# A change to a kernel

A Trainium2 kernel in raw Bass. Each change is traced through the code before it is run; then its result is given, and at the end why.

## The inputs

From the reference program:

~~~python
D_MODEL = 1024
BATCH = 1
SEQ = 256
DEPTH = 2
GRID_W = 64
N_MEM = 256
HEAD_DIM = 64
N_MIX_HEADS = D_MODEL // HEAD_DIM
ML_HEADS = (3 * N_MIX_HEADS) // 8
NA_HEADS = (N_MIX_HEADS - ML_HEADS) // 2
GLA_HEADS = N_MIX_HEADS - ML_HEADS - NA_HEADS
ML_DIM = ML_HEADS * HEAD_DIM
NA_DIM = NA_HEADS * HEAD_DIM
GLA_DK = HEAD_DIM // 2
GLA_KDIM = GLA_HEADS * GLA_DK
GLA_VDIM = GLA_HEADS * HEAD_DIM
D_MIX = ML_DIM + NA_DIM + GLA_VDIM
GLA_RANK = 16
GLA_TAU = 16.0
NA_KH_MAX = 8
NA_KW = 16
ML_CHUNK = 128
GLA_CHUNK = 64
X_HEADS = 4
X_HEAD_DIM = D_MODEL // X_HEADS
D_FF = ((8 * D_MODEL // 3 + 127) // 128) * 128
EPS = 1e-6
IN_SIZES = (ML_DIM, ML_DIM, ML_DIM, ML_DIM, 4 * ML_HEADS,
            NA_DIM, NA_DIM, NA_DIM,
            GLA_KDIM, GLA_KDIM, GLA_VDIM, GLA_VDIM, 2 * GLA_RANK)
IN_COLS = sum(IN_SIZES)
kernel_name = 'hybrid_mlstm_natten_gla_encoder'
~~~

The reference program's inputs, by name, type and shape:

~~~text
x: float32 [1, 256, 1024]
mem: float32 [1, 256, 1024]
mix_norm_g: float32 [2, 1024]
w_in: float32 [2, 1024, 3512]
ml_conv_w: float32 [2, 3, 768]
ml_conv_b: float32 [2, 768]
ml_gate_b: float32 [2, 4, 6]
ml_norm_g: float32 [2, 384]
na_rpb: float32 [2, 5, 15, 31]
gla_a_w2: float32 [2, 2, 16, 160]
gla_a_b: float32 [2, 2, 160]
gla_norm_g: float32 [2, 320]
w_out: float32 [2, 1024, 1024]
xattn_norm_g: float32 [2, 1024]
mem_norm_g: float32 [2, 1024]
w_xq: float32 [2, 1024, 1024]
w_xk: float32 [2, 1024, 1024]
w_xv: float32 [2, 1024, 1024]
w_xo: float32 [2, 1024, 1024]
ffn_norm_g: float32 [2, 1024]
w_up: float32 [2, 1024, 5632]
ffn_conv_w: float32 [2, 3, 2816]
ffn_conv_b: float32 [2, 2816]
w_down: float32 [2, 2816, 1024]
final_norm_g: float32 [1024]
~~~

## The kernel

This version passes the check below. Parts that the changes do not touch are left out, as marked.

~~~python
from contextlib import ExitStack
import concourse.bass as bass
from concourse import mybir
F32 = mybir.dt.float32
F32R = mybir.dt.float32r
ALU = mybir.AluOpType
ACT = mybir.ActivationFunctionType
AX = mybir.AxisListType
P = 128
DM, T, DEPTH = 1024, 256, 2
GW, DH = 64, 64
MLH, NAH, GLH = 6, 5, 5
# ... lines 13 to 18 stand in the diff
KEYS_AT = (0, 8, 24, 32)
XH, XD = 4, 256
FF = 2816
# ... lines 22 to 90 left out
def layer_events(l):
    j = []
    def job(name, bank, unit=None, at=l):
        j.append(((at, name), bank, unit and (at, unit)))
# ... lines 95 to 103 left out
        job("xk1", 0, "xk1")
    job("gq", 1, "gq")
    job("mix", 6, "mix")
    job("qk0", 7, "qk0")
    job("nqk4", 0, "nqk4")
    job("gp", 1)
    job("z0", 2)
    job("z1", 3)
    job("qk1", 4, "qk1")
    job("qk2", 5, "qk2")
    if l == 0:
        for i in range(4):
            job(f"mt_{i}", i)
    tm("v", (7, 6))
# ... lines 118 to 129 left out
    for h in range(NAH + 2):
# ... lines 131 to 135 left out
        if h < NAH and h % 2 == 0:
            for n in range(h, min(h + 2, NAH)):
                job(f"nas{n}", n % 2)
        if h == 0:
            tm("gg", (7, 6))
        for i in NA_FILL[l][h]:
            if i % 2:
# ... lines 143 to 149 stand in the diff
    used("xv0a")
    job("xv0_0", 0)
    for i in range(4):
        job(f"go{i}", 2 + i)
# ... lines 154 to 184 left out
for _l in range(1, DEPTH):
# ... lines 186 to 188 left out
NA_K = range(3, 6)
XATTN = (("xq", 0), ("xq", 1), ("xq", 2), ("xs", 0), ("xs", 1), ("xq_begun", 3), ("xs", 2), ("xq", 3), ("xt", 0), ("xt", 1),
         ("xt", 2), ("xs", 3), ("xo_", 0), ("xo_", 1), ("xt", 3), ("xo_", 2), ("xo_", 3))
def layer_drains(l):
    s, v = [], []
    s += ["xk1"] if l else []
    s += ["gq", "mix", "nqk4", "z0", "z1"]
    v += ["qk0", "gp", "qk1", "qk2", "gt"]
    if l == 0:
        s += [f"mt_{i}" for i in range(4)]
    s += ["v0", "v1"]
    for h in range(MLH):
        v += [f"mlb{h}", f"mls{h}"]
# ... lines 202 to 206 left out
    for h in range(NAH + 2):
# ... lines 208 to 211 left out
        s += [f"xk{i // 2}" for i in NA_FILL[l][h] if i % 2]
        if h < NAH and h % 2 == 0:
            v += [f"nas{n}" for n in range(h, min(h + 2, NAH))]
# ... lines 215 to 221 stand in the diff
    s += ["xs0", "xs1", "xs2", "xs3"]
    v += ["xq0", "xq1", "xq2", "xq3", "xt0", "xt1", "xt2", "xt3"]
    v += ["xw00", "xw01", "xw10", "xw11"]
    s = [(l, n) for n in s]
    s += [(l + 1, "xk0")] if l + 1 < DEPTH else []
# ... lines 227 to 235 left out
DRAIN = {}
for _e, _names in zip("AD", ([x for l in range(DEPTH) for x in layer_drains(l)[i]] for i in range(2))):
    for _i, _n in enumerate(_names):
        DRAIN[_n] = (_e, _i + 1)
# ... lines 240 to 250 left out
R_CW, R_CB, R_GB = 40, 58, 64
# ... lines 252 to 257 left out
def build(nc, a, out):
    with ExitStack() as ctx:
        def sb(name, shape, dt=F32):
            return ctx.enter_context(nc.sbuf_tensor(name, shape, dt))
        def sem(name):
            return ctx.enter_context(nc.semaphore(name))
# ... lines 264 to 272 left out
        gsplit = sb("gsplit", [P, T], F32R)
        ones = sb("ones", [P, T])
        mlm = sb("mlm", [P, 2, T])
# ... lines 276 to 282 stand in the diff
        with ExitStack() as early:
            xql = early.enter_context(nc.sbuf_tensor("xql", [P, KT * T + HALF], F32R))
        with ExitStack() as early:
            early.enter_context(nc.sbuf_tensor("queries_keys", [P, 6 * T], F32))
# ... lines 287 to 290 left out
        with ExitStack() as mixer:
# ... lines 292 to 294 left out
            gv = mixer.enter_context(nc.sbuf_tensor("gv", [P, TT, GV], F32))
# ... lines 296 to 301 left out
        gq = sb("gq", [P, 2, T])
        gk = sb("gk", [P, 2, T])
        gaT = sb("gaT", [P, T])
# ... lines 305 to 309 left out
        gsb = sb("gsb", [24, T])
# ... lines 311 to 319 left out
        bt = sb("bt", [P, 2, NAH * GR, KW])
        ident = sb("ident", [P, P])
        perm = sb("perm", [24, 2, 64])
        unit_row = sb("unit_row", [P, 64], F32R)
        win = sb("win", [P, 2, KW])
# ... lines 325 to 355 left out
        gI, gF, gE, gB, gA = (carve(T, at=3072 + i * T)[0:64, :] for i in range(5))
        hraw = carve(TT, 2, MLH, DH + 1, at=4352)
        zs = carve(4, T)
# ... lines 359 to 362 left out
        b2 = carve(4, T)
        b4 = carve(4, T)
        b3 = carve(4, T)
        ktx = carve(2, TT, P)
        kty = carve(2, TT, 32)
        at = carve(GLH, 2, TT, LG)
# ... lines 369 to 376 left out
        mtm = xk[:].rearrange("p a b -> p (a b)").rearrange("p (t c) -> p t c", t=TT)
# ... lines 378 to 396 left out
        te_done = sem("te_done")
        mix_lo_ready = sem("mix_lo_ready")
        squared = sem("squared")
        drained = {"A": sem("drained_act"), "D": sem("drained_dve")}
        const_ready = sem("const_ready")
        tok_in = [sem(f"tok_in{t}") for t in range(TT)]
        mem_in = sem("mem_in")
        prm_in = sem("prm_in")
        gate_in = sem("gate_in")
# ... lines 406 to 412 left out
        xlo_ready = drained["L"] = sem("xlo_ready")
# ... lines 414 to 425 left out
        bias_ready = sem("bias_ready")
        np_ready = sem("np_ready")
        npn_ready = sem("npn_ready")
        na_hi_ready = sem("na_hi_ready")
        zb_ready = sem("zb_ready")
        zl_ready = sem("zl_ready")
# ... lines 432 to 437 stand in the diff
        xk_hi_ready = sem("xk_hi_ready")
        xk_lo_ready = sem("xk_lo_ready")
        xv_hi_ready = sem("xv_hi_ready")
# ... lines 441 to 453 left out
        def is_filled(eng, l, name):
            eng.wait_ge(te_done, DONE[l, name])
        def is_used(eng, l, unit):
            eng.wait_ge(te_done, USED[l, unit])
        def is_drained(eng, l, name):
            e, i = DRAIN[l, name]
            eng.wait_ge(drained[e], i)
# ... lines 461 to 478 left out
        def _(sp):
            for t in range(TT):
                sp.dma_start(h[:, t, :], a["x"][t * P:(t + 1) * P, :]).then_inc(tok_in[t], 16)
            def load(gu):
                if gu >= RING:
                    sp.wait_ge(lo_done, gu - RING + 1)
                (l, _), m, k0, nk, cols = UNITS[gu]
                dst = raw[:, gu % RING, 0:SIZE[gu]].rearrange("p (k n) -> p k n", k=nk)
                if m == "w_few":
                    sp.dma_start(dst, a[m][l, cols[0][0] // P]).then_inc(landed[gu % RING], 16)
# ... lines 489 to 491 left out
                for c, n in cols:
                    sp.dma_start(dst[:, :, o:o + n], src[:, c:c + n].rearrange("(k p) n -> p k n", p=P)).then_inc(landed[gu % RING], 16)
                    o += n
            def load_gates(l):
# ... lines 496 to 503 stand in the diff
                    sp.dma_start(pcols[:], a["params"]).then_inc(prm_in, 16)
                if name == "nqk4" and l == 0:
                    sp.wait_ge(const_ready, 3)
                    load_gates(0)
                    for t in range(TT):
                        sp.dma_start(mtm[:, t, :], a["mem"][t * P:(t + 1) * P, :]).then_inc(mem_in, 16)
                if name == "nq":
                    if l:
                        sp.wait_ge(mixed_ready, l)
                    sp.dma_start(bt[:].rearrange("p a b c -> p (a b c)"), a["na_bias"][l]).then_inc(bt_in, 16)
                if name == ("xk2" if l else "xk0") and UNITS[gu - 1][0] == (l, "ggb"):
                    is_drained(sp, l, "nv1")
                    for b in range(4):
                        for r in range(GR):
                            o = GW * (r % 2) + KEYS_AT[b]
                            sp.dma_start(nav4[KW * r:KW * r + KW, b, :], nav[o:o + KW, r // 2, :]).then_inc(nav_in, 16)
                if name == "gva" and l + 1 < DEPTH:
                    is_filled(sp, l, "z1")
                    is_drained(sp, l, "mix")
                    load_gates(l + 1)
                load(gu)
            lo_is(sp, DEPTH - 1, "mem", KT - 1)
            hi_is(sp, DEPTH - 1, "mem", KT - 1)
            sp.dma_start(gfin, bass.AP(a["final_norm_g"].tensor, 0, [[0, P], [1, DM]])).then_inc(gfin_in, 16)
            for t, n, by, count in ((0, 0, 0, 1), (0, 1, 0, 2), (1, 1, 1, 1)):
                c = slice(512 * n, 512 * n + 512)
                sp.wait_ge(fin_ready[by], count)
                sp.dma_start(out[t * P:(t + 1) * P, c], tmb[:, t, c]).then_inc(stored, 16)
            sp.wait_ge(stored, 16 * 2 * TT)
        @block.gpsimd
        def _(pool):
# ... lines 535 to 570 left out
            for q, u in ((above, 0), (below, 1)):
                sel(win[q, u, :], ALU.is_ge, NEG, 3, [[4, KW]], -1)
                sel(win[q, u, :], ALU.is_ge, NEG, 60, [[-4, KW]], 1)
            sel(win[above, 1, 0:16], ALU.is_ge, NEG, -29, [[4, 16]], -1)
            sel(win[above, 1, :], ALU.is_ge, NEG, 92, [[-4, KW]], 1)
            sel(bdm[:], ALU.is_ge, 0.0, 0, [[-32, 4], [0, DH]], 1)
# ... lines 577 to 582 stand in the diff
            pe.wait_ge(const_ready, 2)
            def keep_clock(n, bank):
                for _ in range(n):
                    mm(bank[:, 0:P], ident[:], ident[:], start=True, stop=True)
            keep_clock(12, ps[BANK[0, "qk0"]])
            turns = [0]
            for l in range(DEPTH):
                def bank(name, *shape):
                    return bank_of(l, name, *shape)
                def free(name, at=l):
                    prev = before(at, name)
                    if prev:
                        is_drained(pe, *prev)
# ... lines 596 to 606 left out
                def fm_blocks(name, group, blocks, fresh=False, at=l, stepped=False):
# ... lines 608 to 622 left out
                    if blocks[-1][2] == KT and blocks[-1][0] == WCOLS[UNIT[u]] // P - 1:
                        last.then_inc(te_done, 1)
                def fm_alternating(name, group, fresh, ks=range(KT)):
# ... lines 626 to 637 left out
                    if ks[-1] == KT - 1:
                        last.then_inc(te_done, 1)
                def fm_unit(name, group, fresh=False, stepped=False):
                    fm_blocks(name, group, [(f, 0, KT) for f in range(WCOLS[UNIT[l, name]] // P)], fresh, stepped=stepped)
                def input_is(group, kk):
                    if group == "mx" and kk in NA_K:
                        is_drained(pe, l, f"nao{kk - 3}")
                    if group != "mx" or kk in MIXED_K:
                        lo_is(pe, l, group, kk)
                def tm_half(unit, half, names, n, group, fresh=False, tokens=(0, 1), ks=range(4), first=0, ends=3):
                    have((l, unit + half))
                    hi, lo = weights((l, unit + half), 4)
                    for t in tokens:
# ... lines 651 to 661 left out
                        if (half == "b" or t == TT - 1) and k == ends:
                            last.then_inc(te_done, 1)
                def tm_alternating(unit, names, n, group, fresh):
# ... lines 665 to 675 left out
                    last.then_inc(te_done, 1)
# ... lines 677 to 684 left out
                def turn_tokens(group, t):
                    turns[0] += 1
                    pe.wait_ge(xn_ready, turns[0])
                    for i in range(4):
                        for k in (i, i + 4):
                            last = nc.tensor.transpose(turned_bank(l, group, k)[:, t * P:(t + 1) * P], tmb[:, t, k * P:(k + 1) * P], ident[:])
                        if t == TT - 1:
                            last.then_inc(te_done, 1)
# ... lines 693 to 702 left out
                fm_unit("gq", "n1", True)
                fm_unit("mix", "n1")
                fm_unit("qk0", "n1")
                fm_unit("nqk4", "n1")
# ... lines 707 to 721 stand in the diff
                if l == 0:
                    pe.wait_ge(memn_ready, TT)
                    for i in range(4):
                        free(f"mt_{i}")
# ... lines 726 to 730 left out
                        last.then_inc(te_done, 1)
# ... lines 732 to 737 left out
                last.then_inc(te_done, 1)
                def decay_rows(hh):
# ... lines 740 to 744 left out
                    last.then_inc(te_done, 1)
                def ml_output(g):
                    is_drained(pe, l, f"mls{g}")
# ... lines 748 to 754 left out
                    last.then_inc(te_done, 1)
                for hh in range(MLH + 1):
# ... lines 757 to 762 left out
                    if hh < MLH and hh % 2 == 0:
# ... lines 764 to 766 left out
                        for jt in range(TT):
                            for x in range(2):
# ... lines 769 to 771 left out
                                if jt:
                                    last.then_inc(te_done, 1)
                    if hh < MLH:
                        fill(ML_FILL[hh])
                is_drained(pe, l, "nk")
                for hh in range(NAH + 2):
                    if hh in NA_OUT:
                        p = NA_OUT.index(hh)
                        is_drained(pe, l, f"nat{NA_PAIRS[p][-1]}")
                        free(f"nao{p}")
                        if p == 0:
                            pe.wait_ge(nav_in, 16 * 4 * GR * (l + 1))
# ... lines 784 to 788 left out
                        last.then_inc(te_done, 1)
                    if 1 <= hh <= NAH:
                        g = hh - 1
                        pe.wait_ge(npn_ready, NAH * l + g + 1)
# ... lines 793 to 795 left out
                        last.then_inc(te_done, 1)
                    if hh < NAH and hh % 2 == 0:
                        both = range(hh, min(hh + 2, NAH))
                        for n in both:
                            free(f"nas{n}")
                        for b in range(4):
                            for n in both:
# ... lines 803 to 805 left out
                                if b == 3:
                                    last.then_inc(te_done, 1)
# ... lines 808 to 822 left out
                last.then_inc(te_done, 1)
                for d in range(2):
                    for t in range(TT):
                        last = nc.tensor.transpose(bank("kt1", 4, P)[:, 2 * d + t, 0:32], b4[0:32, d * 2 + 1, t * P:(t + 1) * P], ident[0:32, 0:32])
# ... lines 827 to 841 stand in the diff
                def rows(c):
                    return slice(64 * (c % 2), 64 * (c % 2) + 64)
                def cols(c):
                    return slice(c * LG, c * LG + LG)
                def kv_wide(i, n, d, c):
                    return mm(bank(f"kv{i}", 2, T)[:, n, :], ktx[rows(c), d, c // 2, :], gv[rows(c), c // 2, 0:256],
# ... lines 848 to 850 left out
                kv_wide(0, 1, 0, 2).then_inc(te_done, 1)
                kv_wide(1, 1, 1, 3).then_inc(te_done, 1)
                kv_wide(2, 0, 1, 2)
                kv_wide(3, 0, 1, 1)
                for n in range(3):
                    for i, (d, c) in ((2, ((0, 0), (0, 2), (1, 2))[n]), (3, ((0, 1), (1, 3), (1, 1))[n])):
                        last = mm(bank(f"kv{i}")[0:32, 256 + n * 64:320 + n * 64], kty[rows(c), d, c // 2, :], gv[rows(c), c // 2, 256:320],
                                  start=True, stop=True, skip_group_check=True)
                        if n == 2:
                            last.then_inc(te_done, 1)
# ... lines 861 to 867 stand in the diff
                carried = [(d, c, c if d == 0 else NCH - 1 - c) for d in range(2) for c in ((1, 2, 3), (0, 1, 2))[d]]
                begun = set()
                for d, c, n in carried:
                    mm(bank(f"go{c}")[rows(c), 0:256], b2[:, 2 * d, cols(c)], st[:, d, n - 1, 0:256],
                       start=c not in begun, stop=False, skip_group_check=True)
                    begun.add(c)
# ... lines 874 to 886 stand in the diff
                pe.wait_ge(mixed_ready, l + 1)
                for i in range(4):
                    free(f"mx_{i}")
# ... lines 890 to 894 left out
                    last.then_inc(te_done, 1)
# ... lines 896 to 906 left out
                for kind, hh in XATTN:
# ... lines 908 to 913 left out
                    elif kind == "xs":
                        pe.wait_ge(xk_lo_ready, 2 * l + hh // 2 + 1)
                        is_drained(pe, l, f"xq{hh}")
# ... lines 917 to 928 left out
                    else:
                        pe.wait_ge(xv_lo_ready, TT * (l + 1))
                        is_drained(pe, l, f"xt{hh}")
# ... lines 932 to 937 left out
                    last.then_inc(te_done, 1)
# ... lines 939 to 978 left out
        def _(act):
# ... lines 980 to 985 left out
            def drain(ins):
                ins.then_inc(drained["A"], 1)
# ... lines 988 to 996 left out
            def square_all(src, t):
                link(A(tmb[:, t, :], src[:, t, :], ACT.Square, accum_out=ss[:, t, 0:1]))
                A(rt[:, t:t + 1], ss[:, t, 0:1], ACT.Sqrt, scale=1.0 / DM, bias=eps[:, :]).then_inc(rstd_ready, 1)
            nhi = [0]
            def hi_upto(l, unit):
                while nhi[0] <= UNIT[l, unit]:
# ... lines 1003 to 1006 left out
                    A(weight(whi, gu), raw[:, gu % RING, 0:SIZE[gu]], ACT.Copy).then_inc(hi_done, 1)
# ... lines 1008 to 1013 left out
            A(rt[:, 1:2], ss[:, 1, 0:1], ACT.Sqrt, scale=1.0 / DM, bias=eps[:, :]).then_inc(rstd_ready, 1)
            for l in range(DEPTH):
                pcol = pcols[:, l, :]
                def bank(name, *shape):
                    return bank_of(l, name, *shape)
# ... lines 1019 to 1027 left out
                def memory_hi(group, at, ks):
                    for k in ks:
                        A(PAIR[group][0][:, k, :], memT[:, k, :], ACT.Copy, scale=pcols[:, at, R_MN + k:R_MN + k + 1]).then_inc(xhi_ready, 1)
                def take_xk(at, j):
                    is_filled(act, at, f"xk{j}")
                    drain(A(xk[:, 2 * j:2 * j + 2, :], bank_of(at, f"xk{j}", 2, T), ACT.Copy))
                def take(nm):
# ... lines 1035 to 1037 left out
                    if nm == "gk":
                        drain(A(gk[:, 0, :], b2T[:, 0, :], ACT.Copy))
                    elif nm == "nq":
                        A(by_column(naq[:, 0, :]), by_row(b2T[:, 0, :]), ACT.Copy, scale=DH ** -0.5)
                        drain(A(by_column(naq[:, 1, :]), by_row(b2T[:, 1, :]), ACT.Copy, scale=DH ** -0.5))
                    elif nm == "nk":
                        drain(A(nak[:, 0:2, :], b2T, ACT.Copy))
                    elif nm[0] == "o":
                        drain(A(eo[:, int(nm[-1]), :], b[:, 0:ML], ACT.Tanh, scale=0.5))
                    elif nm[:2] == "gg":
                        t = int(nm[-1])
                        A(gg[:, t, :], b[:, 0:GV], ACT.Copy)
                        drain(A(eg[:, t, :], b[:, 0:GV], ACT.Tanh, scale=0.5))
                    else:
                        drain(A((nav if nm[:2] == "nv" else gv)[:, int(nm[-1]), :], b[:, 0:GV], ACT.Copy))
# ... lines 1053 to 1056 left out
                else:
                    for t, n in ((0, 0), (0, 1), (1, 0)):
                        is_drained(act, l - 1, f"fd_{2 * n + t}")
                        square(t, n)
                    split_hi("mix")
                    is_drained(act, l - 1, "fd_3")
# ... lines 1063 to 1065 left out
                    take_xk(l, 1)
                split_hi("qk0")
                act.wait_ge(const_ready, 4)
# ... lines 1069 to 1078 stand in the diff
                        j = 2 * i + f
# ... lines 1080 to 1093 stand in the diff
                A(by_column(naq[0:64, 2, :]), by_row(b[0:64, 0:T]), ACT.Copy, scale=DH ** -0.5)
                drain(A(nak[0:64, 2, :], b[64:128, 0:T], ACT.Copy))
                if l:
                    split_hi("va")
                act.wait_ge(const_ready, 5)
                for z in range(2):
                    is_filled(act, l, f"z{z}")
                    for d in range(2):
                        last = A(zs[:, 2 * d + z, :], bank(f"z{z}", 2, T)[:, d, :], ACT.Identity,
                                 bias=pcol[:, R_GB + 2 * d + z:R_GB + 2 * d + z + 1])
                    drain(last)
                split_hi("va")
                act.wait_ge(gates_ready, l + 1)
                A(gE[:, :], gE[:, :], ACT.Exp)
                act.wait_ge(zb_ready, l + 1)
                link(A(zb, zb, ACT.Exp))
                conv(1)
                split_hi("vb")
                A(gE[:, :], gE[:, :], ACT.Ln, bias=ones[0:64, 0:1]).then_inc(gln_ready, 1)
                A(zb, zb, ACT.Ln, bias=ones[:, 0:1]).then_inc(zl_ready, 1)
                conv(2)
                if l == 0:
                    for i in range(4):
                        is_filled(act, l, f"mt_{i}")
                        drain(A(memT[:, 2 * i:2 * i + 2, :], bank(f"mt_{i}", 2, T), ACT.Copy))
                for i in range(3):
                    if i == 1:
                        split_hi("nq")
                    is_drained(act, l, f"qk{i}")
                    A(qe[:, 2 * i:2 * i + 2, :], qk[:, 2 * i:2 * i + 2, :], ACT.Tanh, scale=0.5).then_inc(tanh_ready, 1)
                for t in range(TT):
                    is_filled(act, l, f"v{t}")
                    drain(A(mv[:, t, :, 0:DH], bank(f"v{t}")[:, 0:ML].rearrange("p (h d) -> p h d", d=DH), ACT.Copy))
                split_hi("nk")
                is_drained(act, l, "gt")
# ... lines 1129 to 1132 left out
                for hh in range(MLH + 1):
                    if hh < MLH:
                        is_drained(act, l, f"mlb{hh}")
                        A(E[:, hh % 2, :], E[:, hh % 2, :], ACT.Exp).then_inc(e_ready, 1)
                    if hh:
                        g = hh - 1
                        is_filled(act, l, f"mlo{g}")
                        drain(A(hraw[:, :, :, g, :], bank(f"mlo{g}")[:, 0:260].rearrange("p (t d e) -> p t d e", t=TT, d=2), ACT.Copy))
                    if hh < MLH:
                        for i, nm in enumerate(ML_FILL[hh]):
                            if i < len(ahead[hh]):
                                split_hi(ahead[hh][i])
                            if hh == MLH - 1 and i == 0:
                                act.wait_ge(bc_ready, l + 1)
                                is_drained(act, l, f"mls{hh}")
                                A(b1[:], zc, ACT.Exp, scale=1.0 / 16).then_inc(eb_ready, 1)
                                A(b3[:], zc, ACT.Exp, scale=-1.0 / 16).then_inc(eb_ready, 1)
                            take(nm)
                split_hi("xk2" if l else "xk0")
                for hh in range(NAH + 2):
                    if hh in NA_OUT:
# ... lines 1154 to 1156 left out
                        A(by_row(yna_hi[r, p, :]), by_column(bank(f"nao{p}")[r, 0:T]), ACT.Copy).then_inc(na_hi_ready, 1)
                    if 1 <= hh <= NAH:
                        is_filled(act, l, f"nat{hh - 1}")
                        drain(A(npt[:, (hh - 1) % 2], bank(f"nat{hh - 1}", 4, P)[:, 0:2, :], ACT.Copy))
                    if hh < NAH and hh % 2 == 0:
                        for n in range(hh, min(hh + 2, NAH)):
                            is_drained(act, l, f"nas{n}")
                            for u in range(2):
                                last = A(np_[:, n % 2, u, :], np_[:, n % 2, u, :], ACT.Exp, scale=-1.0,
                                         bias=nmax[:, 2 * n + u:2 * n + u + 1], accum_out=nsum[:, 2 * n + u:2 * n + u + 1])
# ... lines 1167 to 1226 left out
                def soft(hh):
                    act.wait_ge(xmax_ready, XH * l + hh + 1)
                    for t in range(TT):
                        last = A(xp[:, hh, t, :], bank(f"xs{hh}", TT, T)[:, t, :], ACT.Exp,
                                 bias=nmax[:, 2 * hh + t:2 * hh + t + 1], accum_out=nsum[:, 2 * hh + t:2 * hh + t + 1])
# ... lines 1232 to 1311 left out
        def _(dve):
            V = nc.vector
            ts, tt, stt = V.tensor_scalar, V.tensor_tensor, V.scalar_tensor_tensor
# ... lines 1315 to 1323 left out
            def drain(ins):
                ins.then_inc(drained["D"], 1)
# ... lines 1326 to 1336 left out
            def lo_upto(l, unit):
                while nlo[0] <= UNIT[l, unit]:
# ... lines 1339 to 1345 left out
                    tt(weight(wlo, gu), raw[:, gu % RING, 0:SIZE[gu]], weight(whi, gu), ALU.subtract).then_inc(lo_done, 1)
                    nlo[0] += 1
            for l in range(DEPTH):
                pcol = pcols[:, l, :]
                def bank(name, *shape):
                    return bank_of(l, name, *shape)
                def split_lo(unit):
                    lo_upto(l, unit)
# ... lines 1354 to 1366 left out
                def added(name, n, t):
                    is_filled(dve, l, f"{name}{n}{t}")
                    hh = h[:, t, n * 512:(n + 1) * 512]
                    drain(tt(hh, hh, bank(f"{name}{n}{t}"), ALU.add))
                if l == 0:
                    dve.wait_ge(tok_in[1], 16)
                    V.tensor_tensor_reduce(tmb[:, 1, :], h[:, 1, :], h[:, 1, :], 1.0, 0.0, ALU.mult, ALU.add, ss[:, 1, 0:1]).then_inc(squared, 1)
                    for t in range(TT):
                        dve.wait_ge(tok_in[t], 16)
                        normed(t)
                    dve.wait_ge(prm_in, 16)
# ... lines 1378 to 1389 stand in the diff
                    b = bank(f"qk{i}", 2, T)
                    for f in range(2):
                        j = 2 * i + f
                        ins = stt(y[:, f, 1:T], b[:, f, 0:T - 1], pcol[:, R_CW + j:R_CW + j + 1], y[:, f, 1:T], ALU.mult, ALU.add)
                    link(ins)
                    for f in range(2):
                        j = 2 * i + f
                        ins = stt(y[:, f, 0:T - 1], b[:, f, 1:T], pcol[:, R_CW + 12 + j:R_CW + 13 + j], y[:, f, 0:T - 1], ALU.mult, ALU.add)
                    drain(ins)
                conv(0)
# ... lines 1400 to 1406 stand in the diff
                    split_lo("va")
                is_drained(dve, l, "z1")
                stt(zb, zs[:], -1.0, zs[:], ALU.mult, ALU.min).then_inc(zb_ready, 1)
                split_lo("va")
                conv(1)
                split_lo("vb")
                dve.wait_ge(gln_ready, l + 1)
                link(stt(gF[:, :], gF[:, :], 0.0, gE[:, :], ALU.min, ALU.subtract))
                V.tensor_tensor_scan(gB[0:32, :], ones[0:32, :], gF[0:32, :], 0.0, ALU.mult, ALU.add)
                link(V.tensor_tensor_scan(gB[32:64, ::-1], ones[32:64, :], gF[32:64, ::-1], 0.0, ALU.mult, ALU.add))
                link(tt(gI[:, :], gI[:, :], gB[:, :], ALU.subtract))
# ... lines 1418 to 1422 left out
                tt(gsplit[64:128, :], gA[:, :], gsplit[0:64, :], ALU.subtract).then_inc(scan_ready, 1)
                conv(2)
                for i in range(3):
                    dve.wait_ge(tanh_ready, 3 * l + i + 1)
                    y = qk[:, 2 * i:2 * i + 2, :]
                    stt(y, qe[:, 2 * i:2 * i + 2, :], 1.0, y, ALU.add, ALU.mult).then_inc(qk_ready, 1)
                split_lo("nq")
                is_filled(dve, l, "gt")
                drain(V.tensor_copy(gt[:].rearrange("p t k c -> p (t k) c"), bank("gt", 4, P)[:, :, 0:64]))
                is_drained(dve, l, "gt")
                def decayed():
                    dve.wait_ge(eb_ready, 2 * l + 2)
                    is_drained(dve, l, "gk")
# ... lines 1436 to 1445 left out
                def heads_sum(a, b):
                    is_drained(dve, l, f"mlo{b - 1}")
# ... lines 1448 to 1458 left out
                for hh in range(MLH):
# ... lines 1460 to 1467 left out
                    drain(stt(e[:, 512:768], nb[:, 1, :], aj(1, 1), mlm[:, 1, :], ALU.add, ALU.min))
# ... lines 1469 to 1477 left out
                    drain(stt(w[:, 512:768], s[:, 1, :], sc, e[:, 512:768], ALU.mult, ALU.mult))
                    split_lo(ahead[hh])
                    if hh == 0:
                        dve.wait_ge(zl_ready, l + 1)
                        link(stt(zs[:], zs[:], 0.0, zb, ALU.min, ALU.subtract))
                    if hh == 1:
                        la = zs[:].rearrange("p a b -> p (a b)")
                        bc = tmb[:, 1, :]
                        V.tensor_tensor_scan(bc[:, 0:512], reset[:], la[:, 0:512], 0.0, ALU.mult, ALU.add)
# ... lines 1487 to 1494 stand in the diff
                heads_sum(MLH - 1, MLH)
                def head_squares(v, squares, n, nh):
                    link(tt(squares, v, v, ALU.mult))
                    V.reduce_sum(hs[:, n:n + 2 * nh].rearrange("p (t h) -> p t h", t=TT), squares, AX.X).then_inc(hsum_ready, 1)
# ... lines 1499 to 1509 left out
                def shares_of(g):
                    dve.wait_ge(np_ready, NAH * l + g + 1)
# ... lines 1512 to 1515 left out
                def heads_lo(p):
                    dve.wait_ge(na_hi_ready, 3 * l + p + 1)
                    r = slice(0, 64 * len(NA_PAIRS[p]))
                    drain(tt(by_row(yna_lo[r, p, :]), by_column(bank(f"nao{p}")[r, 0:T]), by_row(yna_hi[r, p, :]), ALU.subtract))
                for hh in range(NAH + 2):
                    if hh < NAH and hh % 2 == 0:
                        if hh == 0:
                            dve.wait_ge(bias_ready, l + 1)
                        for n in range(hh, min(hh + 2, NAH)):
# ... lines 1525 to 1529 left out
                            drain(last)
# ... lines 1531 to 1547 left out
                    if hh == 4:
                        shares_of(4)
                        split_lo("xv0a")
                    if hh == 5:
                        heads_lo(1)
                is_filled(dve, l, "kt0")
                drain(V.tensor_copy(ktx[:].rearrange("p a b c -> p (a b c)"), bank("kt0")))
# ... lines 1555 to 1561 stand in the diff
                                  glm[:].rearrange("p a b c -> p (a b c)"), ALU.mult)
                    drain(last)
                split_lo("xv0b")
                for i in range(4):
                    is_filled(dve, l, f"kv{i}")
# ... lines 1567 to 1576 left out
                dve.sem_inc(drained["D"], 4)
# ... lines 1578 to 1590 left out
                is_drained(dve, l, "go3")
# ... lines 1592 to 1612 left out
                def keys_lo(i):
                    dve.wait_ge(xk_hi_ready, 2 * l + i + 1)
                    ks = slice(4 * i, 4 * i + 4)
                    tt(xlo[:, ks, :], xk[:, ks, :], xhi[:, ks, :], ALU.subtract).then_inc(xk_lo_ready, 1)
                def queries_lo(i):
                    dve.wait_ge(xq_hi_ready, 4 * l + i + 1)
                    ks = slice(2 * i, 2 * i + 2)
                    drain(stt(xq_lo[:, ks, :], bank(f"xq{i}", 2, T), XD ** -0.5, xq_hi[:, ks, :], ALU.mult, ALU.subtract))
                def most(hh):
                    is_filled(dve, l, f"xs{hh}")
                    V.tensor_reduce(nmax[:, 2 * hh:2 * hh + 2], bank(f"xs{hh}", TT, T), AX.X, ALU.max, negate=True).then_inc(xmax_ready, 1)
# ... lines 1624 to 1774 left out
~~~

## The check

Each version is built for the chip and then run in the instruction-level simulator with its race detector on. The run must end, and the outputs must be finite and agree with the reference within bounds. A version can fail by a data race, a semaphore race, a deadlock, NaN or inf, wrong values, a read of memory that it has not written, or a refusal by the build. The simulator fills memory that was never written with NaN and refuses most reads of bytes that still belong to an earlier tile.

## Change 1, to the kernel above

~~~diff
--- before.py
+++ after.py
@@ -13,6 +13,7 @@
 ML, NA, GK, GV = MLH * DH, NAH * DH, GLH * 32, GLH * DH
 TT, KT = T // P, DM // P
 RANK, LG = 16, 64
+GATE_ROWS = ((0, 32), (64, 96))
 NCH = T // LG
 GR = T // GW
 QC, KW = 16, 32
@@ -143,7 +144,7 @@
                 job(f"xk{i // 2}", (7, 6)[i // 2 % 2], f"xk{i // 2}")
     job("kt0", 5)
     job("kt1", 7)
-    for i in range(4):
+    for i in (1, 2, 3, 0):
         job(f"ga{i}", i)
     for i in range(4):
         job(f"kv{i}", 4 + i)
@@ -215,7 +216,7 @@
         if h in NA_OUT[:2]:
             v.append(f"nao{NA_OUT.index(h)}")
     v += ["kt0", "kt1", "nao2"]
-    v += [f"ga{i}" for i in range(4)] + [f"kv{i}" for i in range(4)]
+    v += [f"ga{i}" for i in (1, 2, 3, 0)] + [f"kv{i}" for i in range(4)]
     s += ["xv0_0"] + [f"go{i}" for i in range(4)] + ["xv0_1"]
     v += ["wo00", "wo01", "wo10", "wo11"]
     s += ["xv1_0", "xv1_1"]
@@ -276,7 +277,7 @@
         glm = sb("glm", [P, 2, TT, LG])
         bdm = sb("bdm", [P, 4, DH])
         reset = sb("reset", [P, 2 * T])
-        w2 = sb("w2", [P, 2, 256])
+        w2 = sb("w2", [P, P])
         with ExitStack() as early:
             qk = early.enter_context(nc.sbuf_tensor("qk", [P, 6, T], F32))
             naq = early.enter_context(nc.sbuf_tensor("naq", [P, 3, T], F32))
@@ -432,6 +433,7 @@
         bc_ready = sem("bc_ready")
         eb_ready = sem("eb_ready")
         qd_ready = sem("qd_ready")
+        at_ready = sem("at_ready")
         state_ready = sem("state_ready")
         hsum_ready = sem("hsum_ready")
         hroot_ready = sem("hroot_ready")
@@ -496,8 +498,10 @@
                 sp.dma_start(gbias[:, :], a["ml_gate_b"][l:l + 1].rearrange("o g k -> (o g k)").rearrange("(g k) -> g k", k=1)
                              ).then_inc(gate_in, 16)
                 for z in range(2):
-                    sp.dma_start(w2[96 + RANK * z:96 + RANK * (z + 1), z, 0:GK],
-                                 a["gla_a_w2"][l:l + 1, z].rearrange("o r k -> (o r) k")).then_inc(gate_in, 16)
+                    for d in range(2):
+                        r, n = GATE_ROWS[z][d] + RANK * d, min(P, GK - P * z)
+                        sp.dma_start(w2[r:r + RANK, 0:n],
+                                     a["gla_a_w2"][l:l + 1, d, :, P * z:P * z + n].rearrange("o r k -> (o r) k")).then_inc(gate_in, 16)
             for gu in range(U):
                 l, name = UNITS[gu][0]
                 if name == "mix" and l == 0:
@@ -577,6 +581,10 @@
             sel(bdm[:], ALU.is_ge, 0.0, 31, [[32, 4], [0, DH]], -1)
             step(g.memset(reset[:].rearrange("p (c n) -> p c n", n=LG)[:, :, 0:1], 0.0))
             pool.sem_inc(const_ready, 1)
+            for l in range(DEPTH):
+                pool.wait_ge(drained["D"], DRAIN[l, "ga0"][1])
+                both = [at[:, :, d].rearrange("p h a b -> p h (a b)") for d in range(2)]
+                g.tensor_tensor(both[0], both[0], both[1], ALU.add).then_inc(at_ready, 1)
         @block.tensor
         def _(pe):
             mm = nc.tensor.matmul
@@ -707,15 +715,16 @@
                 pe.wait_ge(const_ready, 5)
                 free("gp")
                 is_drained(pe, l, "mix")
-                mm(bank("gp")[0:64, 0:T], perm[:, 0, :], gsb[:, :], start=True, stop=True)
-                mm(bank("gp")[0:64, T:2 * T], perm[:, 1, :], gsb[:, :], start=True, stop=True).then_inc(te_done, 1)
+                mm(bank("gp")[0:64, 0:T], perm[:, 0, :], gsb[:, :], start=True, stop=True, skip_group_check=True)
+                mm(bank("gp")[64:P, 0:T], perm[:, 1, :], gsb[:, :], start=True, stop=True, skip_group_check=True).then_inc(te_done, 1)
                 if l:
                     fm_blocks("qk1", "n1", [(0, 0, 4)])
-                pe.wait_ge(gate_in, 16 * 3 * (l + 1))
+                pe.wait_ge(gate_in, 16 * 5 * (l + 1))
                 for z in range(2):
                     free(f"z{z}")
                     for d in range(2):
-                        last = mm(bank(f"z{z}", 2, T)[:, d, :], w2[96:128, d, P * z:P * z + P], gaT[96:128, :], start=True, stop=True)
+                        r = slice(GATE_ROWS[z][d], GATE_ROWS[z][d] + 2 * RANK)
+                        last = mm(bank(f"z{z}", 2, T)[:, d, :], w2[r, :], gaT[r, :], start=True, stop=True, skip_group_check=True)
                     last.then_inc(te_done, 1)
                 fm_blocks("qk1", "n1", [(0, 4 if l else 0, KT), (1, 0, KT)])
                 fm_unit("qk2", "n1")
@@ -827,15 +836,16 @@
                 last.then_inc(te_done, 1)
                 for i in range(4):
                     free(f"ga{i}")
-                    for hh in ([0, 4] if i == 0 else [i]):
-                        lane, r = (0, slice(32 * hh, 32 * hh + 32)) if hh < 4 else (1, slice(0, 32))
-                        for d in range(2):
-                            for c in range(NCH):
-                                q = slice(64 * (c % 2), 64 * (c % 2) + 64)
-                                cc = slice(c * LG, c * LG + LG)
-                                last = mm(bank(f"ga{i}", 2, 2, TT, LG)[q, hh // 4, d, c // 2, :], b3[r, 2 * d + lane, cc], b2[r, 2 * d + lane, cc],
-                                          start=True, stop=True, skip_group_check=True)
-                    last.then_inc(te_done, 1)
+                for d in range(2):
+                    for c in range(NCH):
+                        for hh in (0, 1, 2, 3, 4):
+                            lane, r = (0, slice(32 * hh, 32 * hh + 32)) if hh < 4 else (1, slice(0, 32))
+                            q = slice(64 * (c % 2), 64 * (c % 2) + 64)
+                            cc = slice(c * LG, c * LG + LG)
+                            last = mm(bank(f"ga{hh % 4}", 2, 2, TT, LG)[q, hh // 4, d, c // 2, :], b3[r, 2 * d + lane, cc], b2[r, 2 * d + lane, cc],
+                                      start=True, stop=True, skip_group_check=True)
+                            if (d, c) == (1, NCH - 1) and hh:
+                                last.then_inc(te_done, 1)
                 is_drained(pe, l, "kt1")
                 for i in range(4):
                     free(f"kv{i}")
@@ -861,7 +871,7 @@
                 xv0 = ("xv0_0", "xv0_1")
                 tm_half("xv0", "a", xv0, 512, "mem")
                 tm_half("xv0", "b", xv0, 512, "mem", tokens=(0,))
-                is_drained(pe, l, "ga3")
+                pe.wait_ge(at_ready, l + 1)
                 pe.wait_ge(state_ready, l + 1)
                 for i in range(4):
                     free(f"go{i}")
@@ -874,13 +884,12 @@
                 for d, c, n in carried:
                     mm(bank(f"go{c}")[rows(c), 256:320], b2[0:32, 2 * d + 1, cols(c)], st[0:32, d, n - 1, 256:320],
                        start=False, stop=False, skip_group_check=True)
-                for d in range(2):
-                    for hh in range(GLH):
-                        for c in range(NCH):
-                            last = mm(bank(f"go{c}")[rows(c), hh * DH:(hh + 1) * DH], at[rows(c), hh, d, c // 2, :],
-                                      gv[rows(c), c // 2, hh * DH:(hh + 1) * DH], start=False, stop=d == 1, skip_group_check=True)
-                            if d == 1 and hh == GLH - 1:
-                                last.then_inc(te_done, 1)
+                for hh in range(GLH):
+                    for c in range(NCH):
+                        last = mm(bank(f"go{c}")[rows(c), hh * DH:(hh + 1) * DH], at[rows(c), hh, 0, c // 2, :],
+                                  gv[rows(c), c // 2, hh * DH:(hh + 1) * DH], start=False, stop=True, skip_group_check=True)
+                        if hh == GLH - 1:
+                            last.then_inc(te_done, 1)
                 xv1 = ("xv1_0", "xv1_1")
                 tm_half("xv0", "b", xv0, 512, "mem", tokens=(1,))
                 tm_half("xv1", "a", xv1, 512, "mem")
@@ -1069,10 +1078,6 @@
                 is_filled(act, l, "gq")
                 drain(A(gq[:, 0, :], bank("gq", 2, T)[:, 0, :], ACT.Copy, scale=32 ** -0.5))
                 split_hi("nqk4")
-                if l == 0:
-                    act.wait_ge(mem_in, 16 * TT)
-                    for t in range(TT):
-                        square_all(mtm, t)
                 def conv(i):
                     is_filled(act, l, f"qk{i}")
                     for f in range(2):
@@ -1080,14 +1085,19 @@
                         last = A(qk[:, j, :], bank(f"qk{i}", 2, T)[:, f, :], ACT.Identity,
                                  scale=pcol[:, R_CW + 6 + j:R_CW + 7 + j], bias=pcol[:, R_CB + j:R_CB + j + 1])
                     last.then_inc(conv_ready, 1)
-                act.wait_ge(gate_in, 16 * 3 * (l + 1))
+                act.wait_ge(gate_in, 16 * 5 * (l + 1))
                 is_filled(act, l, "mix")
                 b = bank("mix")
                 A(gsb[:, :], b[0:24, 0:T], ACT.Identity, bias=gbias[:, :])
-                A(gaT[96:128, :], b[96:128, 0:T], ACT.Copy)
+                for r in (0, 32, 64, 96):
+                    A(gaT[r:r + 32, :], b[96:128, 0:T], ACT.Copy)
                 A(gq[0:32, 1, :], b[32:64, 0:T], ACT.Copy, scale=32 ** -0.5)
                 drain(A(gk[0:32, 1, :], b[64:96, 0:T], ACT.Copy))
                 split_hi("qk1")
+                if l == 0:
+                    act.wait_ge(mem_in, 16 * TT)
+                    for t in range(TT):
+                        square_all(mtm, t)
                 conv(0)
                 is_filled(act, l, "nqk4")
                 b = bank("nqk4")
@@ -1378,12 +1388,12 @@
                     split_lo("gq")
                 turned("n1", R_MIX)
                 split_lo("nqk4")
+                split_lo("qk1")
                 if l == 0:
                     dve.wait_ge(mem_in, 16 * TT)
                     for t in range(TT):
                         inverse_root(t)
                         ts(mtm[:, t, :], mtm[:, t, :], rt[:, t:t + 1], None, ALU.mult).then_inc(memn_ready, 1)
-                split_lo("qk1")
                 def conv(i):
                     dve.wait_ge(conv_ready, 3 * l + i + 1)
                     y = qk[:, 2 * i:2 * i + 2, :]
@@ -1400,7 +1410,7 @@
                 dve.wait_ge(const_ready, 5)
                 is_filled(dve, l, "gp")
                 V.tensor_copy(gI[:, :], bank("gp")[0:64, 0:T])
-                drain(V.tensor_copy(gF[:, :], bank("gp")[0:64, T:2 * T]))
+                drain(V.tensor_copy(gF[:, :], bank("gp")[64:P, 0:T]))
                 is_drained(dve, l, "gp")
                 stt(gE[:, :], gF[:, :], -1.0, gF[:, :], ALU.mult, ALU.min).then_inc(gates_ready, 1)
                 if l:
@@ -1487,8 +1497,8 @@
                         V.tensor_tensor_scan(bc[:, 1023:511:-1], reset[:], la[:, 1023:511:-1], 0.0, ALU.mult, ALU.add).then_inc(bc_ready, 1)
                     if hh == 2:
                         dve.wait_ge(bt_in, 16 * (l + 1))
-                        w = win[:].rearrange("p u (o c) -> p u o c", o=1).broadcast_to([P, 2, NAH * GR, KW])
-                        tt(bt[:], bt[:], w, ALU.min).then_inc(bias_ready, 1)
+                        inside = win[:].rearrange("p u (o c) -> p u o c", o=1).broadcast_to([P, 2, NAH * GR, KW])
+                        tt(bt[:], bt[:], inside, ALU.min).then_inc(bias_ready, 1)
                 heads_sum(0, MLH - 1)
                 decayed()
                 split_lo("ggb")
@@ -1555,7 +1565,7 @@
                 is_filled(dve, l, "kt1")
                 drain(V.tensor_copy(kty[:].rearrange("p a b c -> p (a b) c"), bank("kt1", 4, P)[:, :, 0:32]))
                 heads_lo(2)
-                for i in range(4):
+                for i in (1, 2, 3, 0):
                     is_filled(dve, l, f"ga{i}")
                     for hh in ([4, 0] if i == 0 else [i]):
                         last = tt(at[:, hh].rearrange("p a b c -> p (a b c)"), bank(f"ga{i}", 2, T)[:, hh // 4, :],
~~~

### Trace

1. The hunks in order.
- `GATE_ROWS = ((0, 32), (64, 96))`, new constant.
- Job order and DVE drain order of `ga` become 1, 2, 3, 0 (banks 1, 2, 3, 0; `te_done`, `drained["D"]`).
- `w2` shrinks from [128, 2, 256] to [128, 128].
- New semaphore `at_ready`.
- `load_gates`: four `w2` DMAs instead of two, so `gate_in` rises 80 a layer.
- Pool: new add of `at[:, :, 1]` into `at[:, :, 0]`.
- PE: second `gp` matmul moves to partitions 64:128; `z` matmuls use four row tiles; `ga` matmuls interleave over heads; the `go` group waits on `at_ready` and reads only `d = 0`.
- ACT: `square_all(mtm)` moves later; `gaT` is written in four quadrants.
- DVE: `split_lo("qk1")` moves earlier; `gF` reads `gp[64:P]`; `w` renamed `inside`; `ga` drain order.

2. `gate_in` counts. One `gbias` DMA plus four `w2` DMAs give 5 × 16 = 80. PE and ACT wait for 80, then 160. Layer 1's loads are issued after `is_filled(sp, l, "z1")`, which follows PE's wait for 80. Each wait is a full count.

3. `w2` contents, with GK = 160.
- z=0, d=0: rows 0:16, columns 0:128.
- z=0, d=1: rows 48:64, columns 0:128.
- z=1, d=0: rows 64:80, columns 0:32.
- z=1, d=1: rows 112:128, columns 0:32.

The matmuls read `w2[0:32]`, `[32:64]`, `[64:96]`, `[96:128]`, all 128 columns. `gaT[r:r+32]` holds d=0's rank rows first and d=1's second, so the placement selects the right half if the rest is zero. The zeroing is not printed: Pool lines 535 to 570 are left out, and `sp.wait_ge(const_ready, 3)` precedes `load_gates(0)`. The diff leaves that place alone, so nothing printed shows an unwritten read.

4. `gaT`. ACT copies `b[96:128]` to partitions 0, 32, 64, 96. The printed `gq[0:32, 1, :]` from `b[32:64]` is a shift of the same kind, quadrant to quadrant. The copies precede the `mix` drain, and PE runs `is_drained(pe, l, "mix")` before `gp` and `z`. Layer 1's writes follow `is_filled(act, 1, "mix")`, which comes after layer 0's `z` matmuls in PE order; the Trainium skill, "TensorE: Matmul & The Clock Gate", says matmuls complete in program order. Ordered.

5. `gp`. Both matmuls read partitions 0:24 (row tile 0) and write partitions 0:64 and 64:128 of bank 1: two column tiles, different quadrants. DVE copies `[64:P, 0:T]` to `gF` on 0:64, one PSUM input, after `is_filled(dve, l, "gp")`. Legal and ordered.

6. `z` matmuls: do two row tiles write one bank unsynchronised?
- z=0, d=0: rows 0:32, tile row 0, output bank 2, partitions 0:128, columns 0:256.
- z=0, d=1: rows 32:64, tile row 32, output bank 2, partitions 0:128, columns 256:512.
- z=1: rows 64:96 then 96:128, both into bank 3.

Before the change both used rows 96:128, one row tile. Now the two matmuls of a bank are adjacent on PE, with only `free(f"z{z}")` before the pair and `then_inc(te_done)` after it. The Trainium skill, "PSUM — Partial Sum Buffer", states that different row tiles cannot access one bank at the same time, that software must synchronise them, and that two such writes into one bank and quadrant raised the collision error at four or more columns. Here both cover all four quadrants with 256 columns, and distinct row tiles run concurrently. `skip_group_check=True` adds no wait. This is a bank conflict on banks 2 and 3 in layer 0, present on every schedule.

7. `ga` matmuls, per (d, c): hh=0 row tile 0, bank 0; hh=1 tile 32, bank 1; hh=2 tile 64, bank 2; hh=3 tile 96, bank 3; hh=4 rows 0:32, tile 0, bank 0. Each bank sees one row tile only. At (1, 3) the increments come on hh = 1, 2, 3, 4, completing ga1, ga2, ga3, ga0, which is the new job order; four increments as before. All four `free` calls precede the loop. Clean.

8. Drains. The list is ga1, ga2, ga3, ga0 and DVE loops `(1, 2, 3, 0)`, one `drain(last)` each. `DRAIN[l, "ga0"]` is the last, and the DVE queue is in order, so it covers all five heads of `at`.

9. Pool add. It waits `drained["D"]` for `ga0`, then adds [128, 5, 128] SBUF views; no PSUM operand. PE waits `at_ready` ≥ 1, then ≥ 2, one incrementer. The removed `is_drained(pe, l, "ga3")` is covered by the chain DVE → Pool → PE. The previous Pool instruction is the `reset` memset, disjoint bytes. Layer 1's DVE writes to `at` follow `is_filled` of `ga`, after PE passed `at_ready` ≥ 1 and ran the `go` matmuls. No cycle: DVE's `ga` drains need nothing after the PE wait. `at` comes from `carve`, whose body is left out; later users of those bytes are not visible.

10. `go` values. The sum over d of `at[d]ᵀ·gv` equals `(at[0] + at[1])ᵀ·gv`, since `gv` does not depend on d. Increments at hh = 4 for c = 0..3 give four, as before. `start=False` onto banks begun by the carried loop, where c takes 1, 2, 3, 0. Correct up to rounding.

11. Moved `square_all`. On ACT it now follows `split_hi("qk1")`; on DVE `inverse_root` follows `split_lo("qk1")`, which needs that `hi_done`. The order of `rstd_ready` increments among themselves is unchanged, with none printed in between. The `mix` drain now comes before the `mem_in` wait. `tmb` and `ss` are written later than before, still ahead of `zl_ready`, which gates the `bc = tmb[:, 1, :]` scan. No deadlock forms.

12. The rename to `inside` leaves `w` bound to the loop's tile; the operand is the same broadcast. Harmless.

13. Weighing. Counts, drains, the Pool add and the reorderings close. The zero fill of `w2` is unprinted and is only a possible fault. The `z` pairs of step 6 write one bank from two row tiles with nothing between them, early in layer 0 and on every schedule, so they rank first. The forecast is a PSUM bank conflict reported as a data race; a refusal at build for the same pair is the less likely form.

Verdict before the run: it fails with a data race (chance of passing: 12 in 100).

### Result

The version failed with a data race.

~~~text
PsumBankConflict: PSUM bank conflict (core 0): PE WRITE(bank2) and the earlier PE WRITE(bank2) both use PSUM bank 2, partitions 0-31, and nothing orders them: the earlier instruction is PE instruction #151 and engine PE is only synchronized with PE instructions through #76. PSUM collision: two Tensor Engine matmuls from different row tiles (stationary operands at SBUF partitions 0 and 32, tiling mode 32x128) write the same PSUM bank quadrant (partitions 0-127 and 0-127) without ordering. The PE array runs different row tiles of one tiling mode concurrently; on trn2 this is NRT error 1004 (PSUM_COLLISION) at 4 or more fp32 columns per matmul and silently wrong sums at 1-2 columns.
Prior Instruction I-688 :  PE Matmult wait:S[xlo_ready]>=5 out=[dt.float32@bank2_set:[[512, 128], [1, 256]]] in=[dt.float32@gaT_set:[[256, 32], [1, 256]], dt.float32@w2_set:[[128, 32], [1, 128]]] start_tensor_calc=True stop_tensor_calc=True tile_size=(32, 128) tile_position=(0, 0) 
Current Instruction I-689 :  PE Matmult out=[dt.float32@bank2_set+256:[[512, 128], [1, 256]]] in=[dt.float32@gaT_set+8192:[[256, 32], [1, 256]], dt.float32@w2_set+4096:[[128, 32], [1, 128]]] start_tensor_calc=True stop_tensor_calc=True tile_size=(32, 128) tile_position=(32, 0)  update:S[te_done]++1
~~~

## Trying a fix

Step 6 found this: I-688 and I-689 are its `z0` pair in bank 2, with row tiles 0 and 32. The `z1` pair in bank 3 repeats it. A repair must make each `d=1` matmul wait for its `d=0` matmul's completion; this keeps `w2` packed.

~~~diff
--- before.py
+++ after.py
@@ -435,4 +435,5 @@
         qd_ready = sem("qd_ready")
         at_ready = sem("at_ready")
+        z_half_done = sem("z_half_done")
         state_ready = sem("state_ready")
         hsum_ready = sem("hsum_ready")
@@ -724,4 +725,7 @@
                     free(f"z{z}")
                     for d in range(2):
+                        if d:
+                            last.then_inc(z_half_done, 1)
+                            pe.wait_ge(z_half_done, 2 * l + z + 1)
                         r = slice(GATE_ROWS[z][d], GATE_ROWS[z][d] + 2 * RANK)
                         last = mm(bank(f"z{z}", 2, T)[:, d, :], w2[r, :], gaT[r, :], start=True, stop=True, skip_group_check=True)
~~~

The increment rides on the `d=0` matmul, so PE starts `d=1` only after that write has landed. The counts are 1 and 2 in layer 0, 3 and 4 in layer 1; each increment is issued before its wait, so no deadlock arises, and `te_done` keeps its counts. One semaphore is added. The unprinted zero fill of `w2` and the later users of `at` remain the main risks of a hidden second fault. Chance of passing: 80 in 100.

The patched version passed the check.

The run confirms that the wait on `z_half_done` clears the conflict for both `z` pairs; the patched version was not run on a chip. The patch cures the fault and gives up the overlap inside each pair. "A repair must make each `d=1` matmul wait" is too strong: a bank for each row tile would also do. No printed line shows another place to mend.

## Why change 1 failed

The rule comes from the Trainium skill, "PSUM — Partial Sum Buffer": different row tiles may not write one bank and quadrant at once, and software must order them. Disjoint columns do not help. Before the change both matmuls of a bank read `w2[96:128, ...]`, one row tile, so queue order was enough.

A run on a chip would be affected too: at 256 columns, above the threshold of four, the skill reports error 1004 (not run here).

The trace in hindsight. Step 6 decided it. The `z1` pair, rows 64:96 and 96:128 in bank 3, went unreported because the run stopped first; the patched version orders it by the same wait. Steps 3, 9 and 11 rested on left-out lines: the zero fill of `w2`, the body of `carve`, and the `rstd_ready` increments. The patched version keeps those lines and passes, so the simulator accepts them. Step 9 is right about the `reset` memset in layer 0 only: in layer 1 the Pool instruction before the add is layer 0's add, on the same bytes and partitions, and the chain `at_ready` → PE → DVE → `drained["D"]` orders the two. The first run also settles step 13's doubt: the build did not refuse the pair.

To carry over. When a change moves the operands of neighbouring matmuls to different start partitions, list row tile against output bank and quadrant for each; two row tiles of one tiling mode that write one bank and quadrant with no wait between them can collide even on disjoint columns.
